# A change to a kernel

A Trainium2 kernel in raw Bass for eight cores. Each change is traced through the code before it is run; then its result is given, and at the end why.

## The inputs

From the reference program:

~~~python
D_MODEL = 1024
BATCH = 4
SEQ = 8192
DEPTH = 1
DEC_BATCH = 32
DEC_SEQ = 64
PAST_LEN = 1024
CHUNK = 64
D_POOL = D_MODEL // 2
POOL_WINDOWS = (2, 4, 8, 16)
N_POOL_GROUPS = 4
POOL_GROUP = D_POOL // N_POOL_GROUPS
POOL_STATE = 15
D_SGU = D_MODEL // 2
N_SGU_GROUPS = 4
SGU_GROUP = D_SGU // N_SGU_GROUPS
SGU_CHUNK = 128
D_IN = 2 * D_POOL + 3 * D_SGU + 2 * D_MODEL
EPS = 1e-6
kernel_name = "pool_sgu_gated_stream_encoder"
def setup_inputs(seed: int = 0) -> dict:
    key = jax.random.key(seed)
    ks = jax.random.split(key, 16)
    f32 = jnp.float32
    def nrm(k, shape, scale):
        return scale * jax.random.normal(k, shape, f32)
    return {
        "x_prompt": nrm(ks[0], (BATCH, SEQ, D_MODEL), 1.0),
        "x_sample": nrm(ks[1], (DEC_BATCH, DEC_SEQ, D_MODEL), 1.0),
        "cache_pool": nrm(ks[2], (DEPTH, DEC_BATCH, POOL_STATE, D_POOL), 1.0),
        "norm_g": 1.0 + nrm(ks[3], (DEPTH, D_MODEL), 0.05),
        "w_in": nrm(ks[4], (DEPTH, D_MODEL, D_IN), D_MODEL ** -0.5),
        "w_pool": nrm(ks[5], (DEPTH, N_POOL_GROUPS, POOL_GROUP, POOL_GROUP), POOL_GROUP ** -0.5),
        "pool_scale": 1.0 + nrm(ks[6], (DEPTH, D_POOL), 0.1),
        "ln_g": 1.0 + nrm(ks[7], (DEPTH, D_SGU), 0.05),
        "ln_b": nrm(ks[8], (DEPTH, D_SGU), 0.02),
        "w_s": nrm(ks[9], (DEPTH, N_SGU_GROUPS, SGU_CHUNK, SGU_CHUNK), SGU_CHUNK ** -0.5),
        "b_s": 1.0 + nrm(ks[10], (DEPTH, N_SGU_GROUPS, SGU_CHUNK), 0.1),
        "w_a": nrm(ks[11], (DEPTH, D_POOL, D_MODEL), D_POOL ** -0.5),
        "w_b": nrm(ks[12], (DEPTH, D_SGU, D_MODEL), D_SGU ** -0.5),
        "w_o": nrm(ks[13], (DEPTH, D_MODEL, D_MODEL), D_MODEL ** -0.5),
        "final_g": 1.0 + nrm(ks[14], (D_MODEL,), 0.05),
    }
~~~

## The kernel

This version passes the check below. Parts that the changes do not touch are left out, as marked.

~~~python
import numpy as np
from contextlib import ExitStack
import concourse.bass as bass
import concourse.mybir as mybir
from concourse.bass_utils import run_bass_kernel_spmd
F32 = mybir.dt.float32
BF16 = mybir.dt.bfloat16
ALU = mybir.AluOpType
AF = mybir.ActivationFunctionType
P = 128
D = 1024
DIN = 4608
DP = 512
TP = 512
TS = 256
H = 16
EPS = 1e-6
WINDOWS = (2, 4, 8, 16)
NPS = 8
NTMP = 10
NX = 5
C_A, C_GA, C_U, C_V, C_GB, C_RA, C_RB = 0, 512, 1024, 1536, 2048, 2560, 3584
class _Op:
    __slots__ = ("eng", "emit", "deps", "token", "is_dma", "name", "needed")
class Sched:
    ENGS = ("pe", "act", "dve", "pool", "sp")
    def __init__(self, nc, stack):
# ... lines 28 to 31 left out
        self.eng_sem = {e: stack.enter_context(nc.semaphore("prog_" + e)) for e in ("pe", "act", "dve", "pool")}
# ... lines 33 to 35 left out
    def _dma_sem(self, name):
        if name not in self.dma_sems:
            self.dma_sems[name] = self.stack.enter_context(self.nc.semaphore("dma_" + name))
            self.dma_cnt[name] = 0
        return self.dma_sems[name]
    def add(self, eng, emit, reads=(), writes=(), dma=None, name=""):
        op = _Op()
        op.eng, op.emit, op.name = eng, emit, name
        op.is_dma = dma is not None
        op.needed = False
        op.token = None
        deps = []
        for k in reads:
            w = self.last_writer.get(k)
            if w is not None:
                deps.append((w, "raw"))
        for k in writes:
            w = self.last_writer.get(k)
            if w is not None:
                deps.append((w, "waw"))
            for r in self.readers.get(k, ()):
                deps.append((r, "war"))
        for k in reads:
            self.readers.setdefault(k, []).append(op)
        for k in writes:
            self.last_writer[k] = op
            self.readers[k] = []
        final = []
        seen = set()
        for d, kind in deps:
            if d is op or id(d) in seen:
                continue
            if (not op.is_dma) and (not d.is_dma) and d.eng == eng == "pe":
                continue
            seen.add(id(d))
            final.append(d)
            d.needed = True
        op.deps = final
        if op.is_dma:
            sem = self._dma_sem(dma)
            self.dma_cnt[dma] += 16
            op.token = (sem, self.dma_cnt[dma])
        self.ops[eng].append(op)
        return op
# ... lines 80 to 101 left out
class Tile:
    def __init__(self, sample, row0, first, last_prompt):
        self.sample = sample
        self.row0 = row0
        self.first = first
        self.last_prompt = last_prompt
        self.T = TS if sample else TP
        self.ns = self.T // P
        self.n32 = []
def build_program(NT):
    nc = bass.Bass("TRN2", target_bir_lowering=False)
    def din(name, shape):
        return nc.dram_tensor(name, list(shape), F32, kind="ExternalInput").ap()
    def dout(name, shape):
        return nc.dram_tensor(name, list(shape), F32, kind="ExternalOutput").ap()
    xp_d = din("xp", [NT * TP, D])
    xh_d = din("xh", [H, D])
    xs_d = din("xs", [TS, D])
    cp_d = din("cp", [60, DP])
    cols_d = din("vecs", [P, 13])
    ident_d = din("ident", [P, P])
    ng_d = din("norm_g", [1, D])
    win_d = din("w_in", [18, P, 2048])
    wpool_d = din("w_pool", [4, P, P])
    lng_d = din("ln_g", [1, DP])
    lnb_d = din("ln_b", [1, DP])
    wst_d = din("w_s", [P, 4, P])
    bs_d = din("b_s", [1, DP])
    wa_d = din("w_a", [4, P, 1024])
    wb_d = din("w_b", [4, P, 1024])
    wo_d = din("w_o", [2, P, 4096])
    fg_d = din("final_g", [1, D])
    yp_d = dout("yp", [NT * TP, D])
    ys_d = dout("ys", [TS, D])
    spp_d = dout("spp", [15, DP])
    sps_d = dout("sps", [60, DP])
# ... lines 138 to 140 left out
    NTT = len(tiles)
    with ExitStack() as st:
        def sb(name, shape, dt):
            return st.enter_context(nc.sbuf_tensor(name, list(shape), dt))
        Win = sb("Win", [P, 18, 8, 256], BF16)
        Wa = sb("Wa", [P, 4, 4, 256], BF16)
        Wb = sb("Wb", [P, 4, 4, 256], BF16)
        Wof = sb("Wo", [P, 4096], F32)
        Wo = Wof[:, :].bitcast(BF16).rearrange("p (h k n) -> p h k n", h=2, k=8)
        Wp = sb("Wp", [P, 4, P], BF16)
        WTp = sb("WTp", [P, 4, P], BF16)
        WTs = sb("WTs", [P, 4, P], BF16)
        g_row = sb("g_row", [P, D], F32)
        fg_row = sb("fg_row", [P, D], F32)
        B2 = sb("B2", [P, 4, P], F32)
        identf = sb("identf", [P, P], F32)
        identb = sb("identb", [P, P], BF16)
        ones = sb("ones", [P, P], F32)
        cols = sb("cols", [P, 16], F32)
        row0 = sb("row0", [1, DP], F32)
        invc = sb("invc", [P, 4, H], F32)
        tmpc = sb("tmpc", [P, H], F32)
        carry = sb("carry", [P, 4, H], F32)
        tails = sb("tails", [P, 4, 64], F32)
        stats = sb("stats", [P, 256], F32)
        xr = [sb("xr%d" % i, [P, D], F32) for i in range(NX)]
        xn = [sb("xn%d" % i, [P, D], BF16) for i in range(2)]
        junk = sb("junk", [P, D], BF16)
        hTf = [sb("hT%d" % i, [P, 8 * TP], BF16) for i in range(2)]
        hTh = sb("hTh", [P, 8, H], BF16)
        tmp = [sb("tmp%d" % i, [P, H + TP], F32) for i in range(NTMP)]
        pa = [sb("pa%d" % i, [P, TP], BF16) for i in range(2)]
        fa = sb("fa", [P, 4, TP], BF16)
        n_buf = sb("n_buf", [P, 4 * DP], BF16)
        s_bf = sb("s_bf", [P, 4, TP], BF16)
        mgf = sb("mg", [P, 2048], F32)
        mg = mgf[:, :].bitcast(BF16).rearrange("p (a b) -> p a b", a=8)
        kx = {}
        ps = [st.enter_context(nc.psum_tensor("ps%d" % i, [P, 512], F32)) for i in range(NPS)]
        S = Sched(nc, st)
        v_ = lambda ap, a: ap.rearrange("p (a b) -> p a b", a=a)
        for ti, t in enumerate(tiles):
            t.b = b = ti % 2
            if t.sample:
                assert b == 1
                t.hT = v_(hTf[1][:, 0:8 * TS], 8)
# ... lines 187 to 205 left out
        kmg = [("mg", j) for j in range(8)]
        def mg_scratch(i):
            return mgf[:, i * 512:(i + 1) * 512], kmg[2 * i:2 * i + 2]
# ... lines 209 to 214 left out
        def take(kind, n):
            k = ctr[kind] % n
            ctr[kind] += 1
            return k
        def stat(n=1):
            slot = take("stat", 32)
            return stats[:, slot * 8:slot * 8 + n], ("stat", slot)
        def next_ps():
            k = take("ps", NPS)
            return ps[k], ("ps", k)
        def next_tmp():
            k = take("tmp", NTMP)
            return tmp[k], ("tmp", k)
        def dma(eng, out, in_, reads, writes, sem, name=""):
            if sem[0] in "cw":
                ctr["uniq"] += 1
                sem = "%s_%d" % (sem, ctr["uniq"])
            return S.add(eng, lambda e, o=out, i=in_: e.dma_start(out=o, in_=i), reads=reads, writes=writes,
                         dma=sem, name=name)
        out_ops = []
        def load_x_sub(t, s, after=()):
            k = take("x", NX)
            kx.setdefault(k, (xr[k], ("x", k)))
            src = (xs_d if t.sample else xp_d)[t.row0 + s * P:t.row0 + (s + 1) * P, :]
            dma("sp", xr[k][:, :], src, list(after), [("x", k)], "x%d" % k, "loadx")
            return k
        def load_block(W, src, key, i, after=()):
            sizes = W.shape[2] * W.shape[3]
            dma("pool", W[:, i, :, :].rearrange("p k n -> p (k n)"), src[i, :, 0:sizes], [],
                [(key, i)] + list(after), "w", key)
        def load_win(c0):
            load_block(Win, win_d, "Win", c0 // 256)
        def win_w(kc, c0):
            return Win[:, c0 // 256, kc, c0 % 256:c0 % 256 + P]
        def quarter(W, kc, j):
            return W[:, j // 2, kc, (j % 2) * P:(j % 2) * P + P]
        def rsqrt_chain(src, pre_scale, rd, nparts=P):
            tt, ktt = stat()
            rs, krs = stat()
            S.add("pool", lambda e: e.tensor_scalar(out=tt[0:nparts, :], in0=src, scalar1=pre_scale, scalar2=EPS,
                                                    op0=ALU.mult, op1=ALU.add), rd, [ktt])
            S.add("pool", lambda e: e.tensor_tensor(out=rs[0:nparts, :], in0=tt[0:nparts, :],
                                                    in1=neghalf[0:nparts, :], op=ALU.pow),
                  [ktt, "neghalf"], [krs])
            return rs, krs
        def prep_square(k, nparts=P):
            ss, kss = stat()
            buf, kb = kx[k]
            S.add("act", lambda e: e.activation(out=junk[0:nparts, :], in_=buf[0:nparts, :], func=AF.Square,
                                                accum_out=ss[0:nparts, :]), [kb], [kss, "junk"])
            rs, krs = rsqrt_chain(ss[0:nparts, :], 1.0 / D, [kss], nparts)
            return k, rs, krs, nparts
        def prep_scale(pk):
            k, rs, krs, nparts = pk
            buf, kb = kx[k]
            xi = take("xn", 2)
            S.add("dve", lambda e: e.scalar_tensor_tensor(
                out=xn[xi][0:nparts, :], in0=buf[0:nparts, :], scalar=rs[0:nparts, :],
                in1=g_row[0:nparts, :], op0=ALU.mult, op1=ALU.mult), [kb, krs, "g_row"], [("xn", xi)])
            return xi
        def bfview(bank):
            return bank[:, :].bitcast(BF16).rearrange("p (k t) -> p k t", k=8)
        def transpose_pe(xi, dst, kdst, n=P):
            bank, bk = next_ps()
            ptv = bfview(bank)
            def tr(e):
                ins = None
                for kc in range(8):
                    ins = e.transpose(out=ptv[:, kc, 0:n], in_=xn[xi][0:n, kc * P:(kc + 1) * P],
                                      identity=identb[0:n, 0:n])
                return ins
            S.add("pe", tr, [("xn", xi), "identb"], [bk])
            return lambda: S.add("act", lambda e: e.activation(out=dst, in_=ptv[:, :, 0:n], func=AF.Copy), [bk],
                                 [kdst])
        def transpose_dma(xi, t, s):
            extra = k_shared if tiles.index(t) == 3 else []
            S.add("sp", lambda e: e.dma_start_transpose(out=t.hT[:, :, s * P:(s + 1) * P], in_=xn[xi][:, :]),
                  reads=[("xn", xi)], writes=[t.khT[s]] + [k for k in extra if k != t.khT[s]],
                  dma="tr%d%d" % (t.b, s), name="xpose")
        def group(cols_n, mms, rk):
            bank, bk = next_ps()
            n = len(mms)
            def mm(e):
                ins = None
                for i, (l, r) in enumerate(mms):
                    ins = e.matmul(out=bank[:, 0:cols_n], lhsT=l, rhs=r, start=(i == 0), stop=(i == n - 1))
                return ins
            S.add("pe", mm, rk, [bk])
            return bank, bk
        def win_group(t, c0):
            return group(t.T, [(win_w(kc, c0), t.hT[:, kc, :]) for kc in range(8)],
                         [("Win", c0 // 256)] + t.khT)
        def v_mm(t, s):
            return group(512, [(t.hT[:, kc, s * P:(s + 1) * P], Win[:, C_V // 256:C_V // 256 + 2, kc, :])
                               for kc in range(8)],
                         [("Win", C_V // 256), ("Win", C_V // 256 + 1), t.khT[s]])
        def v_half(t, s, h, bank, bk):
            i = C_V // 256 + h
            def mm(e):
                ins = None
                for kc in range(8):
                    ins = e.matmul(out=bank[:, h * 256:(h + 1) * 256], lhsT=t.hT[:, kc, s * P:(s + 1) * P],
                                   rhs=Win[:, i, kc, :], start=(kc == 0), stop=(kc == 7))
                return ins
            S.add("pe", mm, [("Win", i), t.khT[s]], [bk])
        def v_norm(t, s, bank, bk):
            st6, k6 = stat(6)
            mv, kmv = stat(2)
            nmr, knm = stat()
            S.add("dve", lambda e: e.bn_stats(out=st6, in_=bank[:, :]), [bk], [k6])
            S.add("dve", lambda e: e.bn_aggr(out=mv, in_=st6), [k6], [kmv])
            rstd, krs = rsqrt_chain(mv[:, 1:2], 1.0, [kmv])
            S.add("pool", lambda e: e.tensor_scalar(out=nmr, in0=mv[:, 0:1], scalar1=rstd, scalar2=-1.0,
                                                    op0=ALU.mult, op1=ALU.mult), [kmv, krs], [knm])
            S.add("act", lambda e: e.activation(out=t.n[:, s, :], in_=bank[:, :], func=AF.Identity,
                                                scale=rstd, bias=nmr), [bk, krs, knm], [t.kn[s]])
            if t.sample:
                n32, kn32 = Wof[:, s * DP:(s + 1) * DP], ("wo_n", s)
                S.add("act", lambda e: e.activation(out=n32, in_=bank[:, :], func=AF.Identity,
                                                    scale=rstd, bias=nmr), [bk, krs, knm, "wo_x"], [kn32])
                t.n32.append((s, n32, kn32))
        lnr = Wof[:, 2048:3072]
        def v_rows_out(t):
            for s, n32, kn32 in t.n32:
                S.add("pool", lambda e, n32=n32: e.tensor_tensor(out=n32, in0=n32, in1=lnr[:, 0:DP],
                                                                 op=ALU.mult), [kn32, "wo_g"], [kn32])
                S.add("pool", lambda e, n32=n32: e.tensor_tensor(out=n32, in0=n32, in1=lnr[:, DP:2 * DP],
                                                                 op=ALU.add), [kn32, "wo_b"], [kn32])
                out_ops.append(dma("sp", sv_d[s * P:(s + 1) * P, :], n32, [kn32], [], "sv%d" % s))
        def tv(buf, lo, hi, sample):
            if sample:
                return buf[:, 0:320].rearrange("p (s l) -> p s l", s=4)[:, :, lo:hi]
            return buf[:, lo:hi]
        def a_group(t, g):
            sl, ksl = next_tmp()
            L = 80 if t.sample else H + TP
# ... lines 351 to 365 left out
            for i in range(g + 1):
# ... lines 367 to 369 left out
                S.add("dve", lambda e, dst=dst, src=src, lo=lo, k=k: e.tensor_tensor(
                    out=tv(dst, lo, L, t.sample), in0=tv(src, lo, L, t.sample), in1=tv(src, lo - k, L - k, t.sample),
                    op=ALU.add), [ksrc], [kdst])
                src, ksrc = dst, kdst
            pi = take("pa", 2)
            pav = pa[pi][:, 0:t.T]
            outv = pav.rearrange("p (s l) -> p s l", s=4) if t.sample else pav
            S.add("dve", lambda e: e.scalar_tensor_tensor(
                out=outv, in0=tv(src, H, L, t.sample), scalar=1.0 / w, in1=tv(sl, H, L, t.sample),
                op0=ALU.mult, op1=ALU.subtract), [ksrc, ksl], [("pa", pi)])
            if t.first:
                S.add("dve", lambda e: e.tensor_tensor(out=tmpc[:, :], in0=src[:, H:2 * H], in1=invc[:, g, :],
                                                       op=ALU.mult), [ksrc, "invc"], ["tmpc"])
                S.add("dve", lambda e: e.tensor_tensor(out=pav[:, 0:H], in0=tmpc[:, :], in1=sl[:, H:2 * H],
                                                       op=ALU.subtract), ["tmpc", ksl], [("pa", pi)])
            if t.sample:
                S.add("dve", lambda e: e.tensor_copy(out=tg, in_=tv(sl, L - H, L, True)), [ksl], [("tails", g)])
            else:
                S.add("dve", lambda e: e.tensor_copy(out=carry[:, g, :], in_=sl[:, TP:TP + H]), [ksl],
                      [("carry", g)])
            return g, pi, sg, ksg
        def a_finish(t, ag):
            g, pi, sg, ksg = ag
            bank, bk = group(t.T, [(Wp[:, g, :], pa[pi][:, 0:t.T])], ["Wp", ("pa", pi)])
            S.add("dve", lambda e: e.scalar_tensor_tensor(
                out=t.fa[:, g, :], in0=bank[:, 0:t.T], scalar=psc_col(g), in1=sg[:, 0:t.T],
                op0=ALU.mult, op1=ALU.mult), [bk, "cols", ksg], [t.kfa[g]])
        def gb_group(t, g):
            bank, bk = win_group(t, C_GB + g * P)
            sg, ksg = next_tmp()
            S.add("act", lambda e: e.activation(out=sg[:, 0:t.T], in_=bank[:, 0:t.T], func=AF.Silu), [bk], [ksg])
            bank2, bk2 = win_group(t, C_U + g * P)
            S.add("dve", lambda e: e.tensor_tensor(out=sg[:, 0:t.T], in0=bank2[:, 0:t.T], in1=sg[:, 0:t.T],
                                                   op=ALU.mult), [bk2, ksg], [ksg])
            return g, sg, ksg
        def z_group(t, gg):
            g, sg, ksg = gg
            bank, bk = next_ps()
            WT = WTs if t.sample else WTp
            def mm(e):
                ins = None
                for s in range(t.ns):
                    ins = e.matmul(out=bank[:, s * P:(s + 1) * P], lhsT=t.n[:, s, g * P:(g + 1) * P],
                                   rhs=WT[:, g, :], start=True, stop=True)
                return ins
            S.add("pe", mm, ["WTs" if t.sample else "WTp"] + t.kn, [bk])
            z, kz = next_tmp()
            if t.sample:
                zv = z[:, 0:TS].rearrange("p (s i) -> p s i", s=4)
                bv = bank[:, 0:TS].rearrange("p (s i) -> p s i", s=4)
                b2 = B2[:, g:g + 1, 0:64].broadcast_to([P, 4, 64])
            else:
                zv = z[:, 0:TP].rearrange("p (s i) -> p s i", s=4)
                bv = bank[:, :].rearrange("p (s i) -> p s i", s=4)
                b2 = B2[:, g:g + 1, :].broadcast_to([P, 4, P])
            S.add("dve", lambda e: e.scalar_tensor_tensor(out=zv, in0=bv, scalar=lng_col(g), in1=b2,
                                                          op0=ALU.mult, op1=ALU.add),
                  [bk, "cols", "B2"], [kz])
            S.add("dve", lambda e: e.tensor_tensor(out=t.s[:, g, :], in0=z[:, 0:t.T], in1=sg[:, 0:t.T],
                                                   op=ALU.mult), [kz, ksg], [t.ks[g]])
        def merge_block(t, j, mid=()):
            T = t.T
            ba, ka = win_group(t, C_RA + j * P)
            sa, ksa = next_tmp()
            S.add("act", lambda e: e.activation(out=sa[:, 0:T], in_=ba[:, 0:T], func=AF.Sigmoid), [ka], [ksa])
            bb, kb = win_group(t, C_RB + j * P)
            sbt, ksb = next_tmp()
            S.add("act", lambda e: e.activation(out=sbt[:, 0:T], in_=bb[:, 0:T], func=AF.Sigmoid), [kb], [ksb])
            for x in mid:
                a_finish(*x)
            ya, kya = group(T, [(quarter(Wa, kc, j), t.fa[:, kc, :]) for kc in range(4)],
                            [("Wa", j // 2)] + t.kfa)
            S.add("dve", lambda e: e.tensor_tensor(out=sa[:, 0:T], in0=ya[:, 0:T], in1=sa[:, 0:T], op=ALU.mult),
                  [kya, ksa], [ksa])
            yb, kyb = group(T, [(quarter(Wb, kc, j), t.s[:, kc, :]) for kc in range(4)],
                            [("Wb", j // 2)] + t.ks)
            S.add("dve", lambda e: e.tensor_tensor(out=sbt[:, 0:T], in0=yb[:, 0:T], in1=sbt[:, 0:T], op=ALU.mult),
                  [kyb, ksb], [ksb])
            S.add("dve", lambda e: e.tensor_tensor(out=t.mg[:, j, :], in0=sa[:, 0:T], in1=sbt[:, 0:T], op=ALU.add),
                  [ksa, ksb], [t.kmg[j]])
# ... lines 450 to 471 left out
        def out_finish(t, o):
# ... lines 473 to 477 left out
            out_ops.append(dma("sp", dst, xr[xk][:, :], [("x", xk)], [], "y%d" % xk, "store"))
        def stage_O(t, xks, last, then=None):
            pend = None
            for s in range(t.ns):
# ... lines 482 to 487 left out
            out_finish(t, pend)
        def state_rows(src, kread, n, outs):
            bank, bk = next_ps()
            def tr(e):
                ins = None
                for g in range(4):
                    ins = e.transpose(out=bank[0:n, g * P:(g + 1) * P], in_=src[:, g, :], identity=identf[:, :])
                return ins
            S.add("pe", tr, kread + ["identf"], [bk])
            sl, ksl = next_tmp()
            S.add("act", lambda e: e.activation(out=sl[0:n, 0:512], in_=bank[0:n, :], func=AF.Copy), [bk], [ksl])
            for i, (r0, dst) in enumerate(outs):
                out_ops.append(dma("sp", dst, sl[r0:r0 + 15, 0:512], [ksl], [], "st%d_%d" % (n, i), "state"))
        cpt = Wof[0:64, 3072:3584]
        def load_tails():
            S.add("dve", lambda e: e.memset(cpt, 0.0), [], ["wo_c"])
            for sg in range(4):
                dma("sp", cpt[sg * H + 1:(sg + 1) * H, :], cp_d[sg * 15:(sg + 1) * 15, :], ["wo_c"],
                    [("cpt", sg)], "c", "cp")
        def spread_tails():
            bank, bk = next_ps()
            def tr(e):
                ins = None
                for g in range(4):
                    ins = e.transpose(out=bank[:, g * 64:(g + 1) * 64], in_=cpt[:, g * P:(g + 1) * P],
                                      identity=identf[0:64, 0:64])
                return ins
            S.add("pe", tr, ["wo_c", "identf"] + [("cpt", sg) for sg in range(4)], [bk])
            S.add("act", lambda e: e.activation(out=tails[:, :, :], in_=bank[:, 0:256].rearrange(
                "p (g l) -> p g l", g=4), func=AF.Copy), [bk], [("tails", g) for g in range(4)])
        WT32, kW32 = mg_scratch(0)
        WS32, kS32 = mg_scratch(1)
        v4 = lambda ap: ap.rearrange("p (g i) -> p g i", g=4)
        WT32v, WS32v = v4(WT32), v4(WS32)
        def load_spatial(eng):
            dma(eng, WT32v[0:64, :, :], wst_d[0:64, :, :], kW32, ["WT0"], "c")
            dma(eng, WT32v[64:128, :, 64:128], wst_d[64:128, :, 64:128], kW32, ["WT1"], "c")
        def load_spatial_s(eng):
            dma(eng, WS32v[0:64, :, 0:64], wst_d[0:64, :, 0:64], kS32, ["WS0"], "c")
            dma(eng, WS32v[64:128, :, 64:128], wst_d[0:64, :, 0:64], kS32, ["WS1"], "c")
        def spread_bs():
            bank, bk = next_ps()
            S.add("pe", lambda e: e.matmul(out=bank[:, :], lhsT=ones[0:1, :], rhs=row0[0:1, :],
                                           start=True, stop=True), ["row0", "ones"], [bk])
            S.add("dve", lambda e: e.tensor_copy(out=B2.rearrange("p g i -> p (g i)"), in_=bank[:, :]), [bk], ["B2"])
        def setup_spatial():
            S.add("act", lambda e: e.activation(out=WTp.rearrange("p g i -> p (g i)"), in_=WT32, func=AF.Copy),
                  kW32 + ["WT0", "WT1"], ["WTp"])
            S.add("act", lambda e: e.activation(out=WTs.rearrange("p g i -> p (g i)"), in_=WS32, func=AF.Copy),
                  kS32 + ["WS0", "WS1"], ["WTs"])
            bank2, bk2 = next_ps()
            S.add("pe", lambda e: e.matmul(out=bank2[:, :], lhsT=ones[:, :], rhs=WT32, start=True, stop=True),
                  kW32 + ["WT0", "WT1", "ones"], [bk2])
            for g in range(4):
                S.add("dve", lambda e, g=g: e.scalar_tensor_tensor(
                    out=B2[:, g, :], in0=bank2[:, g * P:(g + 1) * P], scalar=lnb_col(g), in1=B2[:, g, :],
                    op0=ALU.mult, op1=ALU.add), [bk2, "cols", "B2"], ["B2"])
        def invc_steps():
            S.add("dve", lambda e: e.memset(invc[:, :, :], 0.0), [], ["invc"])
            for g, w in enumerate(WINDOWS):
                for i in range(w - 1):
                    S.add("dve", lambda e, g=g, i=i, w=w: e.memset(invc[:, g, i:i + 1], 1.0 / (i + 1) - 1.0 / w),
                          [], ["invc"])
        def make_invc():
            for g, w in enumerate(WINDOWS):
                S.add("dve", lambda e, g=g, w=w: e.tensor_scalar(
                    out=invc[:, g, :], in0=invc[:, g, :], scalar1=first_col, scalar2=1.0 / w,
                    op0=ALU.mult, op1=ALU.add), ["cols"], ["invc"])
        t0, t1 = tiles[0], tiles[1]
        dma("act", g_row[:, :], ng_d.partition_broadcast(P), [], ["g_row"], "c")
        x0 = [load_x_sub(t0, 0)]
        load_win(C_V)
        load_win(C_V + 256)
        dma("act", identf[:, :], ident_d[:, :], [], ["identf"], "c")
        dma("act", row0[:, :], bs_d[:, :], [], ["row0"], "c")
        dma("act", cols[:, 0:13], cols_d[:, :], [], ["cols"], "c")
        S.add("dve", lambda e: e.memset(ones[:, :], 1.0), [], ["ones"])
        S.add("dve", lambda e: e.memset(neghalf, -0.5), [], ["neghalf"])
        warm, kwarm = stat()
        S.add("act", lambda e: e.activation(out=warm, in_=ones[:, 0:1], func=AF.Square), ["ones"], [kwarm])
        S.add("dve", lambda e: e.memset(WT32v[64:128, :, 0:64], 0.0), [], kW32)
        S.add("dve", lambda e: e.memset(WS32, 0.0), [], kS32)
        load_spatial("act")
        x0 += [load_x_sub(t0, s) for s in range(1, 4)]
        xsk = [load_x_sub(t1, 0)]
        kx["s1"] = (Wof[:, 0:1024], "wo_x")
        kx["h"] = (Wof[:, 1024:2048], "wo_h")
        dma("sp", kx["h"][0][0:H, :], xh_d[:, :], [], ["wo_h"], "c", "loadxh")
        dma("sp", kx["s1"][0], xs_d[P:2 * P, :], [], ["wo_x"], "c", "loadx")
        load_spatial_s("sp")
        load_tails()
        dma("sp", lnr[:, 0:DP], lng_d.partition_broadcast(P), [], ["wo_g"], "c")
        dma("sp", lnr[:, DP:2 * DP], lnb_d.partition_broadcast(P), [], ["wo_b"], "c")
        order = [C_GB, C_U, C_GB + 256, C_U + 256, C_A, C_GA, "Wp", C_A + 256, C_GA + 256]
        for i in range(4):
            order += [C_RA + i * 256, C_RB + i * 256, ("Wa", i), ("Wb", i)]
        kwo = [["wo_x", "wo_h", ("wo_n", 0), ("wo_n", 1)], ["wo_g", "wo_b", "wo_c"] + [("cpt", i) for i in range(4)]]
        def load_weights(n):
            for _ in range(min(n, len(order))):
                w = order.pop(0)
                if w == "Wp":
                    dma("pool", Wp[:, :, :], wpool_d.rearrange("g c d -> c g d"), [], ["Wp"], "w", "wp")
                elif isinstance(w, int):
                    load_win(w)
                else:
                    load_block({"Wa": Wa, "Wb": Wb}[w[0]], {"Wa": wa_d, "Wb": wb_d}[w[0]], *w)
        invc_steps()
        make_invc()
        S.add("dve", lambda e: e.tensor_copy(out=identb[:, :], in_=identf[:, :]), ["identf"], ["identb"])
        spread_bs()
        subs = [(t0, s) for s in range(4)] + [(t1, s) for s in range(2)]
        xk = x0 + xsk + ["s1"]
        vb = {}
        def start_scale(i):
            pk = prep_square(xk[i])
            load_weights(1)
            return prep_scale(pk)
        def start_xpose(i, xi):
            t, s = subs[i]
            return transpose_pe(xi, t.hT[:, :, s * P:(s + 1) * P], t.khT[s])
        def start_v(i, h=None):
            if i not in vb:
                vb[i] = next_ps()
            for hh in range(2) if h is None else (h,):
                v_half(*subs[i], hh, *vb[i])
        def start_norm(i):
            v_norm(*subs[i], *vb[i])
        c = start_xpose(0, start_scale(0))
        xi = start_scale(1)
        c()
        start_v(0, 0)
        c = start_xpose(1, xi)
        xi = start_scale(2)
        c()
        start_v(1, 0)
        c = start_xpose(2, xi)
        xi = start_scale(3)
        c()
        start_v(2, 0)
        for i in range(3):
            start_v(i, 1)
        c = start_xpose(3, xi)
        xi = start_scale(4)
        c()
        start_norm(0)
        start_v(3)
        c = start_xpose(4, xi)
        xih = prep_scale(prep_square("h", H))
        xi = start_scale(5)
        c()
        start_norm(1)
        load_weights(1)
        ch = transpose_pe(xih, hTh[:, :, :], "hTh", H)
        start_v(4)
        c = start_xpose(5, xi)
        ch()
        c()
        start_norm(2)
        load_weights(1)
        start_v(5)
        start_norm(3)
        load_weights(1)
        setup_spatial()
        spread_tails()
        start_norm(4)
        start_norm(5)
        load_weights(len(order))
        v_rows_out(t1)
        for h in range(2):
            load_block(Wo, wo_d, "Wo", h, kwo[h])
        def carry_in(g):
            bankh, bkh = group(H, [(win_w(kc, C_A + g * P), hTh[:, kc, :]) for kc in range(8)],
                               [("Win", g // 2), "hTh"])
            S.add("act", lambda e: e.activation(out=carry[:, g, :], in_=bankh[:, 0:H], func=AF.Copy), [bkh],
                  [("carry", g)])
        def stage_A(ts):
            pend = []
            for g in range(4):
                for t in ts:
                    if t.first:
                        carry_in(g)
                    if len(pend) == 2:
                        a_finish(*pend.pop(0))
                    ag = a_group(t, g)
                    if len(ts) == 1 and pend:
                        a_finish(*pend.pop(0))
                    pend.append((t, ag))
            return pend
        def stage_B(ts, pend):
            gbs = []
            for g in range(4):
                for t in ts:
                    gg = gb_group(t, g)
                    if pend:
                        a_finish(*pend.pop(0))
                    if len(gbs) == len(ts):
                        z_group(*gbs.pop(0))
                    gbs.append((t, gg))
            for x in gbs:
                z_group(*x)
        def stage_M(t, nxt, nx, mid=()):
            pks = []
            def scale_next():
                if pks:
                    s, pk = pks.pop(0)
                    transpose_dma(prep_scale(pk), nxt, s)
            for j in range(8):
                merge_block(t, j, mid if j == 0 else ())
                scale_next()
                if nx is not None and j < nxt.ns:
                    pks.append((j, prep_square(nx[j])))
            while pks:
                scale_next()
        def load_next(t, after=()):
            return [load_x_sub(t, s, after) for s in range(t.ns)]
        stage_B([t0, t1], [])
        pend = stage_A([t0, t1])
        state_rows(tails, [("tails", g) for g in range(4)], 64,
                   [(sg * H + 1, sps_d[sg * 15:(sg + 1) * 15, :]) for sg in range(4)])
        nx = load_next(tiles[2], [("Wb", 3)])
        dma("sp", fg_row[:, :], fg_d.partition_broadcast(P), [], ["fg_row"], "c")
        stage_M(t0, None, None, pend)
        stage_M(t1, tiles[2], nx)
        res0 = load_next(t0)
        res1 = [load_x_sub(t1, 0)]
        stage_O(t0, res0, False, lambda: res1.append(load_x_sub(t1, 1)))
        stage_O(t1, res1, False)
        prev = None
        for ti in range(2, NTT):
            t = tiles[ti]
            nxt = tiles[ti + 1] if ti + 1 < NTT else None
            for s in range(t.ns):
                v_norm(t, s, *v_mm(t, s))
            if prev is not None:
                stage_O(prev[0], prev[1], False)
            pend = stage_A([t])
# ... lines 724 to 738 left out
            def _(eng):
                S.emit_engine("sp", eng)
            @block.tensor
            def _(eng):
                S.emit_engine("pe", eng)
            @block.scalar
            def _(eng):
                S.emit_engine("act", eng)
            @block.vector
            def _(eng):
                S.emit_engine("dve", eng)
            @block.gpsimd
            def _(eng):
                S.emit_engine("pool", eng)
    return nc
_PROG_CACHE = {}
def kernel(x_prompt, x_sample, cache_pool, norm_g, w_in, w_pool, pool_scale, ln_g, ln_b, w_s, b_s,
# ... lines 756 to 758 left out
    B, SEQ, _ = x_prompt.shape
    DB, DS, _ = x_sample.shape
    n_cores = 8
    assert B * 2 == n_cores and DB == 4 * n_cores and DS == 64
    half = SEQ // 2
    NT = half // TP
    assert NT * TP == half
    if NT not in _PROG_CACHE:
        _PROG_CACHE[NT] = build_program(NT)
    nc = _PROG_CACHE[NT]
    def blocks(w, kc, nb, width):
        w = f(w).reshape(kc, P, nb, width)
        return np.ascontiguousarray(w.transpose(2, 1, 0, 3)).reshape(nb, P, kc * width)
    shared = {
        "ident": np.eye(P, dtype=np.float32),
        "norm_g": f(norm_g).reshape(1, D),
        "w_in": blocks(w_in, 8, 18, 256),
        "w_pool": f(w_pool).reshape(4, P, P),
        "ln_g": f(ln_g).reshape(1, DP),
        "ln_b": f(ln_b).reshape(1, DP),
        "w_s": np.ascontiguousarray(f(w_s).reshape(4, P, P).transpose(2, 0, 1)),
        "b_s": f(b_s).reshape(1, DP),
        "w_a": blocks(w_a, 4, 4, 256),
        "w_b": blocks(w_b, 4, 4, 256),
# ... lines 783 to 785 left out
    vec_cols = np.concatenate([f(v).reshape(4, P).T for v in (ln_g, ln_b, pool_scale)], axis=1)
    in_maps = []
    for c in range(n_cores):
        sq, hf = c // 2, c % 2
        m = dict(shared)
        m["xp"] = np.ascontiguousarray(x_prompt[sq, hf * half:(hf + 1) * half, :])
        if hf == 0:
            m["xh"] = np.zeros((H, D), np.float32)
        else:
            m["xh"] = np.ascontiguousarray(x_prompt[sq, half - H:half, :])
        m["xs"] = np.ascontiguousarray(x_sample[4 * c:4 * c + 4].reshape(TS, D))
        m["cp"] = np.ascontiguousarray(cache_pool[0, 4 * c:4 * c + 4].reshape(60, DP))
        first = np.full((P, 1), 1.0 if hf == 0 else 0.0, np.float32)
        m["vecs"] = np.ascontiguousarray(np.concatenate([vec_cols, first], axis=1))
        in_maps.append(m)
    res = run_bass_kernel_spmd(nc, in_maps, core_ids=list(range(n_cores)))
    outs = res.results
    y_prompt = np.empty((B, SEQ, D), np.float32)
    y_sample = np.empty((DB, DS, D), np.float32)
    st_pp = np.empty((1, B, 15, DP), np.float32)
    st_ps = np.empty((1, DB, 15, DP), np.float32)
    st_v = np.empty((1, DB, DS, DP), np.float32)
    for c in range(n_cores):
        sq, hf = c // 2, c % 2
# ... lines 810 to 818 left out
~~~

## The check

Each version is built for the chip and then run in the instruction-level simulator with its race detector on. The run must end, and the outputs must be finite and agree with the reference within bounds. A version can fail by a data race, a semaphore race, a deadlock, NaN or inf, wrong values, a read of memory that it has not written, or a refusal by the build. The simulator fills memory that was never written with NaN and refuses most reads of bytes that still belong to an earlier tile. The race detector takes semaphore waits and drains, with what follows from them, as order. Queue order serves between TensorE's matmuls and transposes, except in the row-tile case below; on another engine it does not order a compute instruction's write after an earlier compute instruction's read, whatever the distance. It also counts as data races, when nothing orders them, two engines on one PSUM bank and 32-partition quadrant, reads included; two matmuls from different row tiles of one tiling mode into one bank and quadrant; and two Pool instructions in which different Q7 cores both read or both write the same 16 partitions, the cores being counted from each operand's start partition. A wait on an engine's compute instruction covers its earlier compute instructions. Most reads of SBUF or PSUM bytes last written under another tensor's name are refused, padding included.

## Change 1, to the kernel above

~~~diff
--- before.py
+++ after.py
@@ -118,8 +118,7 @@
     xh_d = din("xh", [H, D])
     xs_d = din("xs", [TS, D])
     cp_d = din("cp", [60, DP])
-    cols_d = din("vecs", [P, 13])
-    ident_d = din("ident", [P, P])
+    pack_d = din("pack", [P, P + 13])
     ng_d = din("norm_g", [1, D])
     win_d = din("w_in", [18, P, 2048])
     wpool_d = din("w_pool", [4, P, P])
@@ -153,11 +152,12 @@
         g_row = sb("g_row", [P, D], F32)
         fg_row = sb("fg_row", [P, D], F32)
         B2 = sb("B2", [P, 4, P], F32)
-        identf = sb("identf", [P, P], F32)
+        pack = sb("packs", [P, P + 16], F32)
+        identf = pack[:, 0:P]
         identb = sb("identb", [P, P], BF16)
         ones = sb("ones", [P, P], F32)
-        cols = sb("cols", [P, 16], F32)
-        row0 = sb("row0", [1, DP], F32)
+        cols = pack[:, P:P + 16]
+        ibase = sb("ibase", [P, H], F32)
         invc = sb("invc", [P, 4, H], F32)
         tmpc = sb("tmpc", [P, H], F32)
         carry = sb("carry", [P, 4, H], F32)
@@ -177,6 +177,8 @@
         mg = mgf[:, :].bitcast(BF16).rearrange("p (a b) -> p a b", a=8)
         kx = {}
         ps = [st.enter_context(nc.psum_tensor("ps%d" % i, [P, 512], F32)) for i in range(NPS)]
+        row0 = Wof[0:1, 3584:4096]
+        grow = mgf[0:1, 1024:2048]
         S = Sched(nc, st)
         v_ = lambda ap, a: ap.rearrange("p (a b) -> p a b", a=a)
         for ti, t in enumerate(tiles):
@@ -270,7 +272,7 @@
             xi = take("xn", 2)
             S.add("dve", lambda e: e.scalar_tensor_tensor(
                 out=xn[xi][0:nparts, :], in0=buf[0:nparts, :], scalar=rs[0:nparts, :],
-                in1=g_row[0:nparts, :], op0=ALU.mult, op1=ALU.mult), [kb, krs, "g_row"], [("xn", xi)])
+                in1=g_row[0:nparts, :], op0=ALU.mult, op1=ALU.mult), [kb, krs, ("g_row", 0), ("g_row", 1)], [("xn", xi)])
             return xi
         def bfview(bank):
             return bank[:, :].bitcast(BF16).rearrange("p (k t) -> p k t", k=8)
@@ -317,7 +319,7 @@
                                    rhs=Win[:, i, kc, :], start=(kc == 0), stop=(kc == 7))
                 return ins
             S.add("pe", mm, [("Win", i), t.khT[s]], [bk])
-        def v_norm(t, s, bank, bk):
+        def v_norm(t, s, bank, bk, dve=False):
             st6, k6 = stat(6)
             mv, kmv = stat(2)
             nmr, knm = stat()
@@ -326,12 +328,16 @@
             rstd, krs = rsqrt_chain(mv[:, 1:2], 1.0, [kmv])
             S.add("pool", lambda e: e.tensor_scalar(out=nmr, in0=mv[:, 0:1], scalar1=rstd, scalar2=-1.0,
                                                     op0=ALU.mult, op1=ALU.mult), [kmv, krs], [knm])
-            S.add("act", lambda e: e.activation(out=t.n[:, s, :], in_=bank[:, :], func=AF.Identity,
-                                                scale=rstd, bias=nmr), [bk, krs, knm], [t.kn[s]])
+            if dve:
+                S.add("dve", lambda e: e.tensor_scalar(out=t.n[:, s, :], in0=bank[:, :], scalar1=rstd, scalar2=nmr,
+                                                       op0=ALU.mult, op1=ALU.add), [bk, krs, knm], [t.kn[s]])
+            else:
+                S.add("act", lambda e: e.activation(out=t.n[:, s, :], in_=bank[:, :], func=AF.Identity,
+                                                    scale=rstd, bias=nmr), [bk, krs, knm], [t.kn[s]])
             if t.sample:
                 n32, kn32 = Wof[:, s * DP:(s + 1) * DP], ("wo_n", s)
                 S.add("act", lambda e: e.activation(out=n32, in_=bank[:, :], func=AF.Identity,
-                                                    scale=rstd, bias=nmr), [bk, krs, knm, "wo_x"], [kn32])
+                                                    scale=rstd, bias=nmr), [bk, krs, knm, "wo_x", t.kn[s]], [kn32])
                 t.n32.append((s, n32, kn32))
         lnr = Wof[:, 2048:3072]
         def v_rows_out(t):
@@ -379,7 +385,7 @@
                 op0=ALU.mult, op1=ALU.subtract), [ksrc, ksl], [("pa", pi)])
             if t.first:
                 S.add("dve", lambda e: e.tensor_tensor(out=tmpc[:, :], in0=src[:, H:2 * H], in1=invc[:, g, :],
-                                                       op=ALU.mult), [ksrc, "invc"], ["tmpc"])
+                                                       op=ALU.mult), [ksrc, ("invc", g)], ["tmpc"])
                 S.add("dve", lambda e: e.tensor_tensor(out=pav[:, 0:H], in0=tmpc[:, :], in1=sl[:, H:2 * H],
                                                        op=ALU.subtract), ["tmpc", ksl], [("pa", pi)])
             if t.sample:
@@ -394,14 +400,20 @@
             S.add("dve", lambda e: e.scalar_tensor_tensor(
                 out=t.fa[:, g, :], in0=bank[:, 0:t.T], scalar=psc_col(g), in1=sg[:, 0:t.T],
                 op0=ALU.mult, op1=ALU.mult), [bk, "cols", ksg], [t.kfa[g]])
-        def gb_group(t, g):
-            bank, bk = win_group(t, C_GB + g * P)
+        def gb_mm(t, g):
+            return win_group(t, C_GB + g * P)
+        def gb_act(t, bank, bk):
             sg, ksg = next_tmp()
             S.add("act", lambda e: e.activation(out=sg[:, 0:t.T], in_=bank[:, 0:t.T], func=AF.Silu), [bk], [ksg])
+            return sg, ksg
+        def gb_u(t, g, sg, ksg):
             bank2, bk2 = win_group(t, C_U + g * P)
             S.add("dve", lambda e: e.tensor_tensor(out=sg[:, 0:t.T], in0=bank2[:, 0:t.T], in1=sg[:, 0:t.T],
                                                    op=ALU.mult), [bk2, ksg], [ksg])
             return g, sg, ksg
+        def gb_group(t, g, early):
+            sg = early[(t, g)] if (t, g) in early else gb_act(t, *gb_mm(t, g))
+            return gb_u(t, g, *sg)
         def z_group(t, gg):
             g, sg, ksg = gg
             bank, bk = next_ps()
@@ -527,7 +539,7 @@
             dma(eng, WS32v[64:128, :, 64:128], wst_d[0:64, :, 0:64], kS32, ["WS1"], "c")
         def spread_bs():
             bank, bk = next_ps()
-            S.add("pe", lambda e: e.matmul(out=bank[:, :], lhsT=ones[0:1, :], rhs=row0[0:1, :],
+            S.add("pe", lambda e: e.matmul(out=bank[:, :], lhsT=ones[0:1, :], rhs=row0,
                                            start=True, stop=True), ["row0", "ones"], [bk])
             S.add("dve", lambda e: e.tensor_copy(out=B2.rearrange("p g i -> p (g i)"), in_=bank[:, :]), [bk], ["B2"])
         def setup_spatial():
@@ -542,46 +554,51 @@
                 S.add("dve", lambda e, g=g: e.scalar_tensor_tensor(
                     out=B2[:, g, :], in0=bank2[:, g * P:(g + 1) * P], scalar=lnb_col(g), in1=B2[:, g, :],
                     op0=ALU.mult, op1=ALU.add), [bk2, "cols", "B2"], ["B2"])
-        def invc_steps():
-            S.add("dve", lambda e: e.memset(invc[:, :, :], 0.0), [], ["invc"])
-            for g, w in enumerate(WINDOWS):
-                for i in range(w - 1):
-                    S.add("dve", lambda e, g=g, i=i, w=w: e.memset(invc[:, g, i:i + 1], 1.0 / (i + 1) - 1.0 / w),
-                          [], ["invc"])
+        def invc_base():
+            for i in range(H):
+                S.add("dve", lambda e, i=i: e.memset(ibase[:, i:i + 1], 1.0 / (i + 1)), [], [("ib", i)])
         def make_invc():
             for g, w in enumerate(WINDOWS):
                 S.add("dve", lambda e, g=g, w=w: e.tensor_scalar(
+                    out=invc[:, g, :], in0=ibase[:, :], scalar1=-1.0 / w, scalar2=0.0, op0=ALU.add, op1=ALU.max),
+                    [("ib", i) for i in range(H)], [("invc", g)])
+            for g, w in enumerate(WINDOWS):
+                S.add("dve", lambda e, g=g, w=w: e.tensor_scalar(
                     out=invc[:, g, :], in0=invc[:, g, :], scalar1=first_col, scalar2=1.0 / w,
-                    op0=ALU.mult, op1=ALU.add), ["cols"], ["invc"])
+                    op0=ALU.mult, op1=ALU.add), ["cols", ("invc", g)], [("invc", g)])
         t0, t1 = tiles[0], tiles[1]
-        dma("act", g_row[:, :], ng_d.partition_broadcast(P), [], ["g_row"], "c")
+        dma("act", grow, ng_d[:, :], [], ["grow"] + kmg[4:8], "c")
         x0 = [load_x_sub(t0, 0)]
         load_win(C_V)
         load_win(C_V + 256)
-        dma("act", identf[:, :], ident_d[:, :], [], ["identf"], "c")
-        dma("act", row0[:, :], bs_d[:, :], [], ["row0"], "c")
-        dma("act", cols[:, 0:13], cols_d[:, :], [], ["cols"], "c")
+        dma("act", pack[:, 0:P + 13], pack_d[:, :], [], ["identf", "cols"], "c")
         S.add("dve", lambda e: e.memset(ones[:, :], 1.0), [], ["ones"])
         S.add("dve", lambda e: e.memset(neghalf, -0.5), [], ["neghalf"])
         warm, kwarm = stat()
         S.add("act", lambda e: e.activation(out=warm, in_=ones[:, 0:1], func=AF.Square), ["ones"], [kwarm])
+        for _ in range(4):
+            bankw, bkw = next_ps()
+            S.add("pe", lambda e, bankw=bankw: e.matmul(out=bankw[:, 0:P], lhsT=ones[:, :], rhs=ones[:, :], start=True,
+                                                        stop=True), ["ones"], [bkw])
+        invc_base()
         S.add("dve", lambda e: e.memset(WT32v[64:128, :, 0:64], 0.0), [], kW32)
         S.add("dve", lambda e: e.memset(WS32, 0.0), [], kS32)
-        load_spatial("act")
         x0 += [load_x_sub(t0, s) for s in range(1, 4)]
         xsk = [load_x_sub(t1, 0)]
         kx["s1"] = (Wof[:, 0:1024], "wo_x")
         kx["h"] = (Wof[:, 1024:2048], "wo_h")
+        dma("sp", kx["s1"][0], xs_d[P:2 * P, :], [], ["wo_x"], "c", "loadx")
+        dma("sp", row0, bs_d[:, :], [], ["row0"], "c")
+        load_spatial("sp")
+        load_spatial_s("sp")
         dma("sp", kx["h"][0][0:H, :], xh_d[:, :], [], ["wo_h"], "c", "loadxh")
-        dma("sp", kx["s1"][0], xs_d[P:2 * P, :], [], ["wo_x"], "c", "loadx")
-        load_spatial_s("sp")
         load_tails()
         dma("sp", lnr[:, 0:DP], lng_d.partition_broadcast(P), [], ["wo_g"], "c")
         dma("sp", lnr[:, DP:2 * DP], lnb_d.partition_broadcast(P), [], ["wo_b"], "c")
         order = [C_GB, C_U, C_GB + 256, C_U + 256, C_A, C_GA, "Wp", C_A + 256, C_GA + 256]
         for i in range(4):
             order += [C_RA + i * 256, C_RB + i * 256, ("Wa", i), ("Wb", i)]
-        kwo = [["wo_x", "wo_h", ("wo_n", 0), ("wo_n", 1)], ["wo_g", "wo_b", "wo_c"] + [("cpt", i) for i in range(4)]]
+        kwo = [["wo_x", "wo_h", ("wo_n", 0), ("wo_n", 1)], ["wo_g", "wo_b", "wo_c", "row0"] + [("cpt", i) for i in range(4)]]
         def load_weights(n):
             for _ in range(min(n, len(order))):
                 w = order.pop(0)
@@ -591,17 +608,21 @@
                     load_win(w)
                 else:
                     load_block({"Wa": Wa, "Wb": Wb}[w[0]], {"Wa": wa_d, "Wb": wb_d}[w[0]], *w)
-        invc_steps()
-        make_invc()
-        S.add("dve", lambda e: e.tensor_copy(out=identb[:, :], in_=identf[:, :]), ["identf"], ["identb"])
-        spread_bs()
+        for h in range(2):
+            bankg, bkg = next_ps()
+            S.add("pe", lambda e, h=h, bankg=bankg: e.matmul(out=bankg[:, :], lhsT=ones[0:1, :],
+                                                             rhs=grow[:, h * 512:(h + 1) * 512],
+                                                             start=True, stop=True), ["grow", "ones"] + kmg[4:8],
+                  [bkg])
+            S.add("dve", lambda e, h=h, bankg=bankg: e.tensor_copy(out=g_row[:, h * 512:(h + 1) * 512],
+                                                                   in_=bankg[:, :]), [bkg], [("g_row", h)])
         subs = [(t0, s) for s in range(4)] + [(t1, s) for s in range(2)]
         xk = x0 + xsk + ["s1"]
         vb = {}
-        def start_scale(i):
+        def start_square(i):
             pk = prep_square(xk[i])
             load_weights(1)
-            return prep_scale(pk)
+            return pk
         def start_xpose(i, xi):
             t, s = subs[i]
             return transpose_pe(xi, t.hT[:, :, s * P:(s + 1) * P], t.khT[s])
@@ -611,46 +632,46 @@
             for hh in range(2) if h is None else (h,):
                 v_half(*subs[i], hh, *vb[i])
         def start_norm(i):
-            v_norm(*subs[i], *vb[i])
-        c = start_xpose(0, start_scale(0))
-        xi = start_scale(1)
-        c()
-        start_v(0, 0)
-        c = start_xpose(1, xi)
-        xi = start_scale(2)
-        c()
-        start_v(1, 0)
-        c = start_xpose(2, xi)
-        xi = start_scale(3)
-        c()
-        start_v(2, 0)
+            v_norm(*subs[i], *vb[i], True)
+        early = {}
+        pk = start_square(0)
+        S.add("act", lambda e: e.activation(out=identb[:, :], in_=identf, func=AF.Copy), ["identf"], ["identb"])
+        c = start_xpose(0, prep_scale(pk))
+        for i in range(1, 4):
+            xi = prep_scale(start_square(i))
+            c()
+            c = start_xpose(i, xi)
+            start_v(i - 1, 0)
         for i in range(3):
             start_v(i, 1)
-        c = start_xpose(3, xi)
-        xi = start_scale(4)
+        xi = prep_scale(start_square(4))
         c()
         start_norm(0)
+        c = start_xpose(4, xi)
         start_v(3)
-        c = start_xpose(4, xi)
-        xih = prep_scale(prep_square("h", H))
-        xi = start_scale(5)
+        xi = prep_scale(start_square(5))
         c()
         start_norm(1)
+        c = start_xpose(5, xi)
+        eb0 = gb_mm(t0, 0)
+        start_norm(2)
+        c()
+        start_v(4)
+        eb1 = gb_mm(t0, 1)
+        start_norm(3)
+        start_v(5)
         load_weights(1)
-        ch = transpose_pe(xih, hTh[:, :, :], "hTh", H)
-        start_v(4)
-        c = start_xpose(5, xi)
+        ch = transpose_pe(prep_scale(prep_square("h", H)), hTh[:, :, :], "hTh", H)
         ch()
-        c()
-        start_norm(2)
-        load_weights(1)
-        start_v(5)
-        start_norm(3)
-        load_weights(1)
+        early[(t0, 0)] = gb_act(t0, *eb0)
+        early[(t0, 1)] = gb_act(t0, *eb1)
+        start_norm(4)
+        start_norm(5)
+        load_weights(2)
+        spread_bs()
         setup_spatial()
         spread_tails()
-        start_norm(4)
-        start_norm(5)
+        make_invc()
         load_weights(len(order))
         v_rows_out(t1)
         for h in range(2):
@@ -673,11 +694,11 @@
                         a_finish(*pend.pop(0))
                     pend.append((t, ag))
             return pend
-        def stage_B(ts, pend):
+        def stage_B(ts, pend, early=()):
             gbs = []
             for g in range(4):
                 for t in ts:
-                    gg = gb_group(t, g)
+                    gg = gb_group(t, g, early)
                     if pend:
                         a_finish(*pend.pop(0))
                     if len(gbs) == len(ts):
@@ -685,7 +706,7 @@
                     gbs.append((t, gg))
             for x in gbs:
                 z_group(*x)
-        def stage_M(t, nxt, nx, mid=()):
+        def stage_M(t, nxt, nx, mid=(), at2=None):
             pks = []
             def scale_next():
                 if pks:
@@ -694,19 +715,21 @@
             for j in range(8):
                 merge_block(t, j, mid if j == 0 else ())
                 scale_next()
+                if j == 2 and at2 is not None:
+                    at2()
                 if nx is not None and j < nxt.ns:
                     pks.append((j, prep_square(nx[j])))
             while pks:
                 scale_next()
         def load_next(t, after=()):
             return [load_x_sub(t, s, after) for s in range(t.ns)]
-        stage_B([t0, t1], [])
+        stage_B([t0, t1], [], early)
         pend = stage_A([t0, t1])
-        state_rows(tails, [("tails", g) for g in range(4)], 64,
-                   [(sg * H + 1, sps_d[sg * 15:(sg + 1) * 15, :]) for sg in range(4)])
         nx = load_next(tiles[2], [("Wb", 3)])
         dma("sp", fg_row[:, :], fg_d.partition_broadcast(P), [], ["fg_row"], "c")
-        stage_M(t0, None, None, pend)
+        stage_M(t0, None, None, pend, lambda: state_rows(
+            tails, [("tails", g) for g in range(4)], 64,
+            [(sg * H + 1, sps_d[sg * 15:(sg + 1) * 15, :]) for sg in range(4)]))
         stage_M(t1, tiles[2], nx)
         res0 = load_next(t0)
         res1 = [load_x_sub(t1, 0)]
@@ -770,7 +793,6 @@
         w = f(w).reshape(kc, P, nb, width)
         return np.ascontiguousarray(w.transpose(2, 1, 0, 3)).reshape(nb, P, kc * width)
     shared = {
-        "ident": np.eye(P, dtype=np.float32),
         "norm_g": f(norm_g).reshape(1, D),
         "w_in": blocks(w_in, 8, 18, 256),
         "w_pool": f(w_pool).reshape(4, P, P),
@@ -796,7 +818,7 @@
         m["xs"] = np.ascontiguousarray(x_sample[4 * c:4 * c + 4].reshape(TS, D))
         m["cp"] = np.ascontiguousarray(cache_pool[0, 4 * c:4 * c + 4].reshape(60, DP))
         first = np.full((P, 1), 1.0 if hf == 0 else 0.0, np.float32)
-        m["vecs"] = np.ascontiguousarray(np.concatenate([vec_cols, first], axis=1))
+        m["pack"] = np.ascontiguousarray(np.concatenate([np.eye(P, dtype=np.float32), vec_cols, first], axis=1))
         in_maps.append(m)
     res = run_bass_kernel_spmd(nc, in_maps, core_ids=list(range(n_cores)))
     outs = res.results
~~~

### Trace

1. Hunks in order.
- `pack_d` [128,141] replaces `vecs` and `ident`. `identf` and `cols` become views of `pack`. `ibase` is new.
- `row0` moves to `Wof[0:1, 3584:4096]`; `grow` is `mgf[0:1, 1024:2048]`.
- `prep_scale` reads `("g_row",0/1)`.
- `v_norm` gains a DVE normalise; the ACT `n32` op gains the read `t.kn[s]`.
- `invc` gets one key per group.
- `gb_group` splits into `gb_mm`, `gb_act`, `gb_u` with `early`.
- `spread_bs` reads the new `row0`.
- `invc_base` and `make_invc` are rewritten.
- Prologue: DMAs moved between queues, four warm matmuls, `g_row` broadcast through PE, `kwo[1]` gains `"row0"`.
- Start sequence reordered; `identb` is now copied on ACT.
- `state_rows` moves into `stage_M` at j == 2.
- Host builds `pack`.

2. Aliases. `grow` covers fp32 columns 1024..2047 of `mgf`. One `kmg` key covers 256 fp32 columns, so these are `kmg[4:8]`, named by both the DMA and the matmuls. `WT32` and `WS32` take columns 0..1023, which are disjoint. `row0` sits past `cpt` (3072..3583), inside Wo half 1 (2048..4095), and `load_block(Wo, wo_d, "Wo", h, kwo[h])` now writes `"row0"`, so it waits for the `spread_bs` matmul. Both views keep their tensor's name.

3. `pack`. The DMA fills columns 0..140. Columns 141..143 are left for items such as `neghalf`, whose definition is left out (lines 209 to 214). `memset(neghalf, -0.5)` still precedes its readers under its own key, and the 13 loaded columns match the old `cols[:, 0:13]`.

4. `invc` values. The first op gives max(1/(i+1) − 1/w, 0). For w = 4 that is 0.75, 0.25, 0.083, then 0 from i = 3, as the old memsets gave. The second op reads and writes `("invc", g)`, so it carries a wait. `make_invc()` is added before `stage_A`.

5. `g_row`. K = 1 matmuls of `ones[0:1, :]` with fp32 `grow`, 512 columns, one bank each. Both operands start at partition 0. DVE copies PSUM to SBUF under `[bkg]`, and `prep_scale` reads both halves. All operands are legal.

6. PSUM rotation, `take("ps", 8)`, counted from the first call (n, bank = n mod 8):
- n0..3 warm matmuls, banks 0..3; n4, n5 `bankg`, banks 4, 5.
- n6 xpose0, bank 6; n7 xpose1, bank 7; n8 `vb[0]`, bank 0.
- n9 xpose2, bank 1; n10 `vb[1]`, bank 2; n11 xpose3, bank 3; n12 `vb[2]`, bank 4.
- n13 xpose4, bank 5; n14 `vb[3]`, bank 6; n15 xpose5, bank 7.
- n16 `eb0`, bank 0; n17 `vb[4]`, bank 1; n18 `eb1`, bank 2; n19 `vb[5]`, bank 3.
- n20 `ch`, bank 4; n21 `spread_bs`, bank 5; n22 `bank2`, bank 6; n23 `spread_tails`, bank 7.

Is any bank rewritten before its reader has been added? A start offset would not alter this, since reuse is always eight calls later.
- n14 and n15 reuse n6 and n7, whose copies `c()` were added in the loop.
- n16 reuses `vb[0]`: `start_norm(0)` is already added.
- n17 reuses xpose2, copied at i = 3.
- n18 reuses `vb[1]`: `start_norm(1)` precedes it.
- n19 reuses xpose3, copied by the `c()` after `start_square(4)`.
- n20 reuses `vb[2]`: `start_norm(2)` precedes it.
- n21 reuses xpose4 and n22 reuses `vb[3]`, both read earlier.
- `eb0` and `eb1` are read by `gb_act` before n24 and n26; `vb[4]` and `vb[5]` are normalised before n25 and n27.

Each of these reuses finds its readers registered and receives the "war" wait.

7. Do the early matmuls find their data? `gb_mm(t0, 0)` reads `("Win", 8)` and all `t0.khT`. The order list pops C_GB at `start_square(0)`, and xpose3's copy is added before `eb0`. g = 1 is column 2176, also block 8. The six `start_square` calls pop C_GB, C_U, C_GB+256, C_U+256, C_A and C_GA, and `load_weights(len(order))` empties the list before `stage_B`. `start_v(i - 1, 0)` follows the `c()` that writes `khT[i-1]`; `start_v(4)` and `start_v(5)` likewise follow their copies.

8. Two engines reading one bank in `v_norm`. For sample subtiles DVE (`bn_stats`, then the new `tensor_scalar`) and ACT (`n32`) both read the bank. The Trainium skill, PSUM page, counts a ScalarE read against a VectorE read on one bank and quadrant as a collision. The ACT op now reads `t.kn[s]`, written by the DVE `tensor_scalar`, and a wait on that instruction covers the earlier `bn_stats`. The `tensor_scalar` has one PSUM tensor input and two fp32 pointer scalars, which is legal.

9. Does `n32` overwrite x too soon? `n32` lies in `Wof[:, 0:1024]`, the `wo_x` buffer, and names `"wo_x"` only as a read. `start_norm(4)` writes columns 0..511, which `prep_square` and `prep_scale` of "s1" read. The ACT op waits on the DVE normalise of sub 4, which is added after `prep_scale` of sub 5 on DVE, so that read is covered. That `prep_scale` waited on `krs`, which follows the ACT Square through Pool, so the Square's read is covered as well.

10. Rings.
- `xn` has two slots: scales 0..5 and h alternate, and each slot's transpose is added before the scale two later. The h scale reuses slot 0 after xpose4.
- `stat` has 32 slots: a square takes 3, a norm 5. Each slot's readers are added within a few calls. In the start sequence `pk` is consumed at once.
- `tmp` has 10 slots: early takes 0 and 1. `stage_B` then takes (t1,0) = 2, z = 3, (t1,1) = 4, z = 5, (t0,2) = 6, z = 7, (t1,2) = 8, z = 9, and (t0,3) = 0. Slot 0 was released by `z_group(t0,0)`; the next z takes slot 1 after `z_group(t0,1)`. No live slot is taken.

11. `gb_group(t, g, early)` with the default `()` evaluates `(t, g) in ()` as false, so later calls work unchanged. `Tile` is hashable by identity.

12. Moved `state_rows`. Removing it from after `stage_A` shifts `tmp` by one for the pending `sg` tiles of (t0,3) and (t1,3), read in `merge_block` j = 0 after `sa` and `sbt` are taken. The slot count of `a_group` is left out (lines 351 to 365). Removal leaves fewer takes between allocation and read, so no live slot is reached sooner. At j == 2 the block's `sa` and `sbt` have all readers added, and `pend` is consumed. The PE transposes read `("tails", g)`, and the store reads `ksl`, so a later reuse of that slot waits for the DMA token.

13. Deadlock on queues. Dependencies always point to earlier-added ops and each engine emits in the order of addition, so no cycle forms, provided `emit_engine` (left out) keeps that order. `load_spatial("sp")` waits on DVE memsets that depend on nothing. Each "c" DMA takes its own semaphore: `ident` and `vecs` merge and the rest are unchanged in number, so the count falls by one.

14. Warm matmuls. They are full 128-row fp32 matmuls into banks 0..3 with no reader. The next writers of those banks are transposes and v matmuls in the same full tiling, ordered by the PE queue. The K = 1 matmuls on banks 4 and 5 are separated from the next PE writers by waits on the DVE copies. `v_half` h = 1 starts only after the h = 0 group in that bank has finished, and clearing bits leaves the data intact.

15. B2. `spread_bs` is added directly before `setup_spatial`, whose updates read and write `"B2"`. `mg` writes in `merge_block` come after PE and ACT reads of `WT32` that carry `kW32`.

16. Weighing. No certain or possible fault follows from the printed lines. SBUF growth is 64 bytes for `ibase`, against 2 KiB freed by `row0`. The riskiest new access is the ACT read of the sample v bank beside the new DVE read, closed by `[bk, krs, knm, "wo_x", t.kn[s]]`; next is the eight-bank rotation of step 6. The forecast is a pass, with residual risk in the lines left out.

Verdict before the run: it passes the check (chance of passing: 80 in 100).

### Result

The version passed the check. It also gave the right result on a Trainium2 chip.

## Why change 1 passed

A near version failed with a data race:

~~~text
PsumBankConflict: PSUM bank conflict (core 0): DVE READ(ps1) and the earlier Activation READ(ps1) both use PSUM bank 1, partitions 0-31, and nothing orders them: the earlier instruction is Activation instruction #21 and engine DVE is only synchronized with Activation instructions through #17.
Prior Instruction I-5386 : ACT Activation out=[dt.float32@Wo_set:[[4096, 128], [1, 512]]] in=[dt.float32@ps1_set:[[512, 128], [1, 512]], dt.float32@stats_set+96:[[256, 128], [1, 1]], dt.float32@stats_set+112:[[256, 128], [1, 1]], 0] func=ActivationFunctionType.Identity  update:S[prog_act]++1
[cut]
~~~

From that version to this one:

~~~diff
--- before.py
+++ after.py
@@ -338,5 +338,5 @@
                 n32, kn32 = Wof[:, s * DP:(s + 1) * DP], ("wo_n", s)
                 S.add("act", lambda e: e.activation(out=n32, in_=bank[:, :], func=AF.Identity,
-                                                    scale=rstd, bias=nmr), [bk, krs, knm, "wo_x"], [kn32])
+                                                    scale=rstd, bias=nmr), [bk, krs, knm, "wo_x", t.kn[s]], [kn32])
                 t.n32.append((s, n32, kn32))
         lnr = Wof[:, 2048:3072]
~~~

The weakest place is `v_norm` for the sample subtiles. The change moves the bf16 normalise to DVE (`tensor_scalar(out=t.n[:, s, :], in0=bank[:, :], ...)`), while the `n32` activation still reads that bank on ACT. The deciding rule is in the Trainium skill, "PSUM — Partial Sum Buffer": two engines on one bank and quadrant collide, reads included. The message agrees.

`Sched.add` draws no edge between two readers of `bk`. With reads `[bk, krs, knm, "wo_x"]`, both ops are released by the same Pool results and nothing orders them. Adding `t.kn[s]` makes ACT wait for the DVE write, hence for its read of the bank.

The message fits subtile 4. `vb[4]` is the `next_ps` call with 17 before it, so `ps1`. Before `start_norm(4)`, `stat` has been taken 1 + 7×3 + 4×5 = 42 times. That puts `nmr` at take 44 (slot 12, offset 96) and `rs` at take 46 (slot 14, offset 112), as printed. The DVE reader is cut from the message. It is likely the `tensor_scalar`, since `bn_stats` precedes ACT through `bn_aggr` and `knm`.

In the original kernel both normalising reads ran on ACT behind that chain, so DVE had finished with the bank. The near version on a chip: not run.

The trace in hindsight. Step 8 decided it: it named the ACT and DVE reads of one bank and closed them with `t.kn[s]`, the line the near version lacks. Step 6 placed `vb[4]` on bank 1, which the message confirms. Steps 3, 12 and 13 rested on left-out lines: the definition of `neghalf`, the `tmp` takes in `a_group`, and the order kept by `emit_engine`. The pass settles those doubts for the check, and the chip run gave right values.

To carry over. When one of two readers of a PSUM bank moves to another engine, check that an explicit edge orders the two, because a scheduler that tracks only read-after-write, write-after-read and write-after-write adds none between reads.
